# A change to a kernel

A Trainium2 kernel in raw Bass. Each change is traced through the code before it is run; then its result is given, and at the end why.

## The inputs

From the reference program:

~~~python
D_MODEL = 1024
BATCH = 1
SEQ = 256
DEPTH = 1
MEM_LEN = 256
ATT_HEADS = 8
ATT_HEAD_DIM = 64
ATT_WIDTH = ATT_HEADS * ATT_HEAD_DIM
MOBA_BLOCK = 256
MOBA_TOPK = 3
QUERY_CHUNK = 32
REL_BUCKETS = 32
REL_MAX_DIST = 128
CONV_WIDTH = D_MODEL // 2
CONV_K = 3
XATT_HEADS = 4
XATT_HEAD_DIM = 128
XATT_WIDTH = XATT_HEADS * XATT_HEAD_DIM
N_BRANCH = 3
N_EXPERTS = 32
TOP_K = 4
D_EXPERT = D_MODEL
SWIGLU_LIMIT = 7.0
SWIGLU_ALPHA = 1.702
ROUTE_BLOCK = 128
EPS = 1e-5
NEG = -1e30
IN_COLS = 3 * ATT_WIDTH + 3 * CONV_WIDTH + XATT_WIDTH + N_BRANCH * D_MODEL
kernel_name = "hybrid_moba_shortconv_xattn_moe"
_drawn_inputs = setup_inputs
def setup_inputs(seed: int = 0) -> dict:
    key = jax.random.key(seed)
    ks = jax.random.split(key, 24)
    f32 = jnp.float32
    L = DEPTH
    def nrm(k, shape, fan_in):
        return jax.random.normal(k, shape, f32) * (fan_in ** -0.5)
    def gain(k, shape):
        return 1.0 + 0.05 * jax.random.normal(k, shape, f32)
    return {
        "x": jax.random.normal(ks[0], (BATCH, SEQ, D_MODEL), f32),
        "mem": jax.random.normal(ks[1], (BATCH, MEM_LEN, D_MODEL), f32),
        "rel_bias": 0.3 * jax.random.normal(ks[2], (REL_BUCKETS, ATT_HEADS), f32),
        "norm_mix_g": gain(ks[3], (L, D_MODEL)),
        "w_in": nrm(ks[4], (L, D_MODEL, IN_COLS), D_MODEL),
        "b_gate": 0.1 * jax.random.normal(ks[5], (L, N_BRANCH, D_MODEL), f32),
        "conv_w": nrm(ks[6], (L, CONV_K, CONV_WIDTH), CONV_K),
        "norm_mem_g": gain(ks[7], (L, D_MODEL)),
        "w_mem_kv": nrm(ks[8], (L, D_MODEL, 2 * XATT_WIDTH), D_MODEL),
        "w_br_att": nrm(ks[9], (L, ATT_WIDTH, D_MODEL), ATT_WIDTH),
        "w_br_conv": nrm(ks[10], (L, CONV_WIDTH, D_MODEL), CONV_WIDTH),
        "w_br_xatt": nrm(ks[11], (L, XATT_WIDTH, D_MODEL), XATT_WIDTH),
        "w_out": nrm(ks[12], (L, D_MODEL, D_MODEL), D_MODEL),
        "norm_ffn_g": gain(ks[13], (L, D_MODEL)),
        "w_router": nrm(ks[14], (L, D_MODEL, N_EXPERTS), D_MODEL),
        "b_router": 0.01 * jax.random.normal(ks[15], (L, N_EXPERTS), f32),
        "w_gu": nrm(ks[16], (L, N_EXPERTS, D_MODEL, 2 * D_EXPERT), D_MODEL),
        "b_gu": 0.01 * jax.random.normal(ks[17], (L, N_EXPERTS, 2 * D_EXPERT), f32),
        "w_down": nrm(ks[18], (L, N_EXPERTS, D_EXPERT, D_MODEL), D_EXPERT),
        "b_down": 0.01 * jax.random.normal(ks[19], (L, N_EXPERTS, D_MODEL), f32),
        "norm_final_g": gain(ks[20], (D_MODEL,)),
    }
def setup_inputs(seed=0):
    import zlib
    import numpy as np
    out = dict(_drawn_inputs(seed))
    spreads = {}
    factors = {'norm_mem_g': 3.748, 'b_router': 3.136, 'b_gu': 8.0, 'b_down': 8.0}
    for name, (base, spread) in spreads.items():
        noise = np.random.default_rng([zlib.crc32(name.encode()), seed]).standard_normal(out[name].shape)
        drawn = base * np.exp(spread * noise) if base else spread * noise
        out[name] = __import__('jax').numpy.asarray(drawn.astype(out[name].dtype))
    for name, factor in factors.items():
        out[name] = (out[name] * factor).astype(out[name].dtype)
    return out
~~~

## The kernel

This version passes the check below. Parts that the changes do not touch are left out, as marked.

~~~python
import concourse.bass as bass
from concourse import mybir
import numpy as np
import math
from contextlib import ExitStack
P = 128
D = 1024
S = 256
M = 256
ATT_H, ATT_D = 8, 64
X_H, X_D = 4, 128
CONV = 512
E = 32
TOPK = 4
BUCKETS = 32
MAX_DIST = 128
EPS = 1e-5
NEG = -1e30
LIMIT = 7.0
ALPHA = 1.702
F = D
KC = D // P
TT = S // P
SLOTS = 64
PASSES = S // SLOTS
STEPS = PASSES * E
TOEP = 3 * P - 1
RING = 16
PIECE = 2048
DRING = 4
QA, KA, VA, CB, CC, CU, QX, GL = 0, 512, 1024, 1536, 2048, 2560, 3072, 3584
PROJ = ([("w_mem_kv", 256 * j) for j in (2, 3, 0, 1)]
        + [("w_in", col + 256 * j) for col in (QA, KA, VA, CC, CU, QX, CB) for j in range(2)])
BRANCHES = [(1, "w_br_conv"), (0, "w_br_att"), (2, "w_br_xatt")]
GROUPS = [(b, w, half) for b, w in BRANCHES for half in range(2)]
N_PROJ = len(PROJ)
FIRST_HEAD = N_PROJ - ATT_H
N_MIX = N_PROJ + 3 * len(GROUPS) + 4
FIRST_CONV = PROJ.index(("w_in", CU))
HEADS = ATT_H + X_H
MIX_RING = 8
LAST_PIECE_SLOT = 12
def merged_tile(n):
    return GROUPS[n // 2][2] * 4 + (n % 2) * 2
def mixer_slot(p):
    return LAST_PIECE_SLOT if p == N_MIX - 1 else (p + 1 - (N_MIX - MIX_RING)) % MIX_RING
def mixer_loads(p):
    return sum(mixer_slot(q) == mixer_slot(p) for q in range(p + 1))
def loads_before(slot):
    return sum(mixer_slot(q) == slot for q in range(N_MIX))
C_ID, C_TRI, C_SLOT, C_HALF, C_PICK = 0, P, 2 * P, 3 * P, 4 * P
C_KEPT = C_PICK + STEPS + 1
def shape_constants():
# ... lines 54 to 57 left out
    c[:, C_SLOT:C_SLOT + P] = np.tile(np.arange(1, SLOTS + 1), 2)[None]
# ... lines 59 to 72 left out
def trunk_layer(nc, a, out, scratch):
    ctx = ExitStack()
    with ctx:
        build(nc, a, out, scratch, ctx)
def build(nc, a, out, scratch, ctx):
# ... lines 78 to 81 left out
    ALU = mybir.AluOpType
    ACT = mybir.ActivationFunctionType
    AX = mybir.AxisListType
    def sb(name, shape, dt=fp32):
        return nc.alloc_sbuf_tensor(name, shape, dt)
    at_of = {}
    def region(name, shape):
        tensor = sb(name, shape)
        at_of[name] = nc.sbuf_base - 4 * math.prod(shape[1:])
        return tensor
    def rounded(name, shape, where, at):
        return nc.alloc_sbuf_tensor_at(name, shape, fp32r, offset=at_of[where] + 4 * at)
    ring = region("ring", [P, RING, PIECE])
    dring = region("dring", [P, DRING, PIECE])
# ... lines 96 to 105 left out
                                   offset=at_of["region_r"] + 4 * 5384)
    cols = sb("cols", [P, 60])
    zero = sb("zero", [P, 2])
    stats = sb("stats", [P, 3, HEADS, 2])
    norm = sb("norm", [P, 4, 8])
    more_i32 = sb("more_i32", [1, 1], i32)
    ident = consts[:, C_ID:C_ID + P]
    before = consts[:, C_TRI:C_TRI + P]
    slot_no = consts[:, C_SLOT:C_SLOT + P]
    half_of = consts[:, C_HALF:C_HALF + P]
    pick = consts[:, C_PICK:C_KEPT]
    g_mix, g_mem, g_ffn = cols[:, 0:8], cols[:, 8:16], cols[:, 16:24]
    b_gate = cols[:, 24:48]
    conv_w = cols[:, 48:60]
    top, negtop, sums = stats[:, 0], stats[:, 1], stats[:, 2]
    w_high = [rounded(f"w_high{n}", [P, PIECE], "ring", (13 + n) * PIECE) for n in range(3)]
    w_low = [rounded(f"w_low{n}", [P, PIECE], "ring", n * PIECE) for n in range(LAST_PIECE_SLOT + 1)]
    hT = dring[:, 0, :].rearrange("p (c t) -> p c t", c=KC)
    hT_low = rounded("hT_low", [P, KC, S], "dring", 0)
    hT_high = rounded("hT_high", [P, KC, S], "dring", PIECE)
    memT = dring[:, 2, :].rearrange("p (c t) -> p c t", c=KC)
    memT_low = rounded("memT_low", [P, KC, M], "dring", 2 * PIECE)
    memT_high = rounded("memT_high", [P, KC, M], "dring", 3 * PIECE)
    qk = dring[:, 2, :].rearrange("p (c t) -> p c t", c=8)
    y_att_high = rounded("y_att_high", [P, 4, S], "dring", 2 * PIECE)
    y_att_low = rounded("y_att_low", [P, 4, S], "dring", 2 * PIECE + 1024)
    merged = dring[:, 3, :].rearrange("p (c t) -> p c t", c=KC)
    merged_low = rounded("merged_low", [P, KC, S], "dring", 3 * PIECE)
    merged_high = rounded("merged_high", [P, KC, S], "region_r", 0)
    mem_nat = region_x[:, :].rearrange("p (t d) -> p t d", t=TT)
    qx = region_x[:, 0:1024].rearrange("p (c t) -> p c t", c=X_H)
    kx = region_x[:, 1024:2048].rearrange("p (c t) -> p c t", c=X_H)
    y_x_high = rounded("y_x_high", [P, X_H, S], "region_x", 0)
    y_x_low = rounded("y_x_low", [P, X_H, S], "region_x", 1024)
    x2 = mem_nat
    x_nat = region_h[:, :].rearrange("p (t d) -> p t d", t=TT)
    probs = [region_h[:, 512 * n:512 * n + 512] for n in range(2)]
    probsT = [region_h[:, 1024 + 512 * n:1024 + 512 * n + 512] for n in range(2)]
    x_again = x_nat
# ... lines 145 to 149 left out
    bias = region_r[:, 0:2048].rearrange("p (h k) -> p h k", h=ATT_H)[:, :, ::-1]
# ... lines 151 to 156 left out
    sig = [region_r[:, 5128 + 512 * n:5640 + 512 * n] for n in range(2)]
# ... lines 158 to 193 left out
    bank = [nc.alloc_psum_tensor(f"bank{n}", [P, 512], fp32) for n in range(8)]
    acc = [bank[0:2], bank[2:4]]
    gate_ps, lin_ps, tr_ps, y_ps = bank[4], bank[5], bank[6], bank[7]
    def sem(name):
        return ctx.enter_context(nc.semaphore(name))
# ... lines 199 to 209 left out
    pieces_used, downs_used = sem("pieces_used"), sem("downs_used")
# ... lines 211 to 220 left out
    conv_high, conv_parts, y_att_high_ready = sem("conv_high"), sem("conv_parts"), sem("y_att_high_ready")
    merged_high_ready, merged_parts = sem("merged_high_ready"), sem("merged_parts")
    x_rstd_ready = sem("x_rstd_ready")
    cols_sb, dist_sb, mean_done, normed = sem("cols_sb"), sem("dist_sb"), sem("mean_done"), sem("normed")
    proj_sb, att_scores_read, top_ready = sem("proj_sb"), sem("att_scores_read"), sem("top_ready")
    probs_ready, merged_sb, x2_sb, h2_sb = sem("probs_ready"), sem("merged_sb"), sem("x2_sb"), sem("h2_sb")
    x2T_sb, logit_parts_sb, w_rt_ready, counting_ready = sem("x2T_sb"), sem("logit_parts_sb"), sem("w_rt_ready"), sem("counting_ready")
    h2_scale_ready, place_ready = sem("h2_scale_ready"), sem("place_ready")
    best_ready, mask_sb, weights_sb, wexpT_sb = sem("best_ready"), sem("mask_sb"), sem("weights_sb"), sem("wexpT_sb")
    passes_ready = sem("passes_ready")
    gat_ready, sca_ready, sel_ready, xg_sb = sem("gat_ready"), sem("sca_ready"), sem("sel_ready"), sem("xg_sb")
    g_ready, up_read, hid_half, hid_ready = sem("g_ready"), sem("up_read"), sem("hid_half"), sem("hid_ready")
    scaT_sb, y_ready = sem("scaT_sb"), sem("y_ready")
    fin_sb, gained_out, dve_step = sem("fin_sb"), sem("gained_out"), sem("dve_step")
    last_half_squared = sem("last_half_squared")
    last_slot_in, y_first_half, scale_ready, scaled = sem("last_slot_in"), sem("y_first_half"), sem("scale_ready"), sem("scaled")
    x2T_copied = sem("x2T_copied")
    sq_done, root_done, exp_done, probsT_sb = sem("sq_done"), sem("root_done"), sem("exp_done"), sem("probsT_sb")
    y_att_sb, gates_sb, router_exp = sem("y_att_sb"), sem("gates_sb"), sem("router_exp")
    sig_ready, hidT_sb, w_slot_ready, y_high = sem("sig_ready"), sem("hidT_sb"), sem("w_slot_ready"), sem("y_high")
    block = ctx.enter_context(nc.Block())
    @block.sync
    def _(sp):
        def mixer_piece(p, src, chunks):
            if p >= MIX_RING:
                sp.wait_ge(pieces_used, p - MIX_RING + 1)
            q = mixer_slot(p)
            sp.dma_start(ring[:, q, :].rearrange("p (c n) -> p c n", c=chunks), src).then_inc(piece_in[q], 16)
        def up_chunks(expert, slot, c, n):
            m, k = c // 4, c % 4
            sp.dma_start(ring[:, slot:slot + n, :].rearrange("p k n -> p (k n)"),
                         a["w_gu"][0, bass.ds(expert, 1), m * 512:(m + 1) * 512, :]
                         .rearrange("e (p k) n -> p (e k n)", k=4)[:, k * PIECE:(k + n) * PIECE]).then_inc(piece_in[slot], 16)
        sp.dma_start(consts[:, 0:P], a["consts"][:, 0:P]).then_inc(ident_in, 16)
        first = ring[:, mixer_slot(0), :].rearrange("p (c n) -> p c n", c=KC)
        first_src = a["w_mem_kv"][0, :, PROJ[0][1]:PROJ[0][1] + 256].rearrange("(c p) n -> p c n", p=P)
        for t in range(TT):
# ... lines 258 to 284 left out
        def expert_up(expert, slot0, uses, n=4):
            for c in range(0, KC, n):
                sp.wait_ge(pieces_used, uses + c + n - 1)
                up_chunks(expert, slot0 + c, c, n)
        def down_slots(expert, j, n):
            m, k = j // 2, j % 2
            sp.dma_start(dring[:, j:j + n, :].rearrange("p k n -> p (k n)"),
                         a["w_down"][0, bass.ds(expert, 1), m * 512:(m + 1) * 512, :]
                         .rearrange("e (p k) n -> p (e k n)", k=4)[:, k * PIECE:(k + n) * PIECE]).then_inc(down_in[j], 16)
        def expert_down(expert, uses, n=2):
            for j in range(0, DRING, n):
                sp.wait_ge(downs_used, uses + j + n - 1)
                down_slots(expert, j, n)
        sp.wait_ge(pieces_used, N_PROJ + 12)
        down_slots(0, 2, 1)
        for c in range(0, KC, 2):
            sp.wait_ge(pieces_used, N_MIX - MIX_RING + 1 + c)
            up_chunks(1, c, c, 2)
            if c == 2:
                down_slots(0, 0, 1)
                down_slots(0, 1, 1)
        up_chunks(0, 14, 6, 2)
        sp.wait_ge(pieces_used, N_MIX)
        up_chunks(0, 12, 4, 2)
        down_slots(0, 3, 1)
        sp.wait_ge(passes_ready, 1)
        more = sp.value_load(more_i32[0:1, 0:1], min_val=0, max_val=PASSES - 1)
        for expert, slot0 in ((2, 8), (3, 0)):
            for c in range(KC):
                sp.wait_ge(pieces_used, N_MIX + (expert - 2) * KC + c + 1)
                up_chunks(expert, slot0 + c, c, 1)
        expert_down(1, 1)
        for c, n in ((0, 1), (1, 1), (2, 1), (3, 1), (4, 2), (6, 2)):
            sp.wait_ge(pieces_used, N_MIX - RING + 33 + c + n - 1)
            up_chunks(4, 8 + c, c, n)
        expert_down(2, 5)
# ... lines 321 to 328 left out
        def half_up(expert, h):
            sp.wait_ge(pieces_used, ups + expert * KC + 4 * h + 3)
            up_chunks(expert, 8 * (1 - expert % 2) + 4 * h, 4 * h, 4)
        for expert in range(E - 10, E - 5):
# ... lines 333 to 340 left out
        expert_up(E - 2, 8, ups + (E - 2) * KC, 2)
        sp.wait_ge(pieces_used, more * (KC * E) + (KC * (E - 2) + N_MIX))
        sp.dma_start(b_down, a["b_down"][0]).then_inc(b_down_in, 16)
        expert_down(E - 3, downs + (E - 3) * DRING)
        for c, n in ((0, 2), (2, 2), (4, 2), (6, 1), (7, 1)):
            sp.wait_ge(pieces_used, ups + (E - 1) * KC + c + n - 1)
            up_chunks(E - 1, c, c, n)
        expert_down(E - 2, downs + (E - 2) * DRING, 1)
# ... lines 349 to 353 left out
        for k, landed in ((2, down_in[DRING - 1]), (3, last_slot_in)):
            sp.dma_start(dring[:, DRING - 1, (k - 2) * D:(k - 1) * D], last_rows[:, k, :]).then_inc(landed, 16)
        sp.dma_start(gain_out, a["norm_final_g"].unsqueeze(0).broadcast_to([P, D])).then_inc(final_gain_in, 16)
        for half in range(2):
# ... lines 358 to 363 left out
    def _(pool):
        pool.wait_ge(dist_sb, 1)
        pool.dma_start(scratch[:, 0:TOEP], bias_of_dist).then_inc(scratch_out, 16)
        pool.wait_ge(scratch_out, 16)
        pool.dma_start(region_r[:, 0:2048].rearrange("p (h k) -> p h k", h=ATT_H), bass.AP(scratch.tensor, 0, [[1, P], [384, ATT_H], [1, 2 * P]])).then_inc(bias_in, 16)
        pool.wait_ge(conv_parts, 2)
        pool.dma_start(b_gu, a["b_gu"]).then_inc(b_gu_in, 16)
        pool.wait_ge(merged_sb, 2 * len(GROUPS))
        pool.dma_start(w_rt, a["w_router"][0].rearrange("(c p) e -> p c e", p=P)).then_inc(router_in, 16)
        pool.dma_start(b_rt, a["b_router"].broadcast_to([P, E])).then_inc(router_in, 16)
        pool.dma_start(g_fours.rearrange("p (m k) -> p m k", k=4),
                       bass.AP(a["rows"].tensor, 16 * P, [[4, P], [512, 2], [1, 4]])).then_inc(g_fours_in, 16)
    @block.scalar
    def _(act):
# ... lines 378 to 381 left out
        def square_sums(src, into, n, t):
            act.activation(into[:, t, :], src[:, t, :], ACT.Square, accum_out=norm[:, n, t:t + 1]).then_inc(sq_done, 1)
        def root(n):
            act.wait_ge(mean_done, n + 2)
            act.activation(norm[:, n, 4:6], norm[:, n, 2:4], ACT.Sqrt).then_inc(root_done, 1)
        def w_high_part(p):
            if p >= N_MIX:
                return
            q = mixer_slot(p)
            act.wait_ge(piece_in[q], 16 * mixer_loads(p))
            if p >= 3:
                act.wait_ge(pieces_used, p - 2)
            act.activation(w_high[p % 3][:, :], ring[:, q, :], ACT.Copy).then_inc(w_high_ready, 1)
        def act_high_part(u, src, dst):
            act.wait_ge(gained, u + 1)
            t, half = u % 4 // 2, u % 2
            cut = (slice(None), slice(4 * half, 4 * half + 4), slice(t * P, (t + 1) * P))
            act.activation(dst[cut], src[cut], ACT.Copy).then_inc(act_high, 1)
        def w_high_half_part(half, ready):
            cut = slice(half * 1024, half * 1024 + 1024)
            act.activation(w_high[0][:, cut], ring[:, mixer_slot(0), cut], ACT.Copy).then_inc(ready, 1)
# ... lines 403 to 436 left out
        def probsT_copy(hh):
            act.wait_ge(probsT_done, hh + 1)
            n = 384 if hh < ATT_H else 512
            act.activation(probsT[hh % 2][:, 0:n], bank[4][:, 0:n], ACT.Copy).then_inc(probsT_sb, 1)
        def pv_high(hh):
            if hh < ATT_H and hh % 2 == 0:
                return
            u, dst = ((hh // 2, y_att_high[:, hh // 2, :]) if hh < ATT_H else
                      (hh - ATT_H // 2, y_x_high[:, hh - ATT_H, :]))
            act.wait_ge(pv_done, u + 1)
            act.activation(dst, bank[5][:, 0:256], ACT.Copy).then_inc(y_att_high_ready, 1)
        def heads(j):
            if 0 <= j - 3 < ATT_H:
                pv_high(j - 3)
            if 0 <= j - 2 < HEADS:
                probsT_copy(j - 2)
            if ATT_H <= j - 3 < HEADS:
                pv_high(j - 3)
            if 0 <= j < HEADS:
                exp(j)
        for p in range(N_PROJ):
            if p == 2:
                for u in range(4):
                    act_high_part(4 + u, hT, hT_high)
            if p:
                w_high_part(p + 3)
            if PROJ[p][0] == "w_in" and CB <= PROJ[p][1] < CC:
                k = (PROJ[p][1] - CB) // P
                act.wait_ge(proj_sb, p + 1)
                act.activation(y_conv_high[:, k:k + 2, :], y_conv[:, k:k + 2, :], ACT.Copy).then_inc(conv_high, 1)
            heads(p - FIRST_HEAD)
        def sigmoid(n):
            b, _, half = GROUPS[n // 2]
            act.wait_ge(pieces_used, N_PROJ + 3 * (n // 2) + n % 2 + 1)
            if n >= 2:
                act.wait_ge(merged_sb, n - 1)
            for k in range(2):
                tile = b * 8 + half * 4 + (n % 2) * 2 + k
                last = act.activation(sig[n % 2][:, k * 256:k * 256 + 256], bank[n % 2][:, k * 256:k * 256 + 256],
                                      ACT.Sigmoid, bias=b_gate[:, tile:tile + 1])
            last.then_inc(gates_sb, 1)
        def merged_high_part(n):
            if n < 8:
                return
            tile = merged_tile(n)
            act.wait_ge(merged_sb, n + 1)
            act.activation(merged_high[:, tile:tile + 2, :], merged[:, tile:tile + 2, :], ACT.Copy)\
                .then_inc(merged_high_ready, 1)
        for g in range(len(GROUPS)):
            p = N_PROJ + 3 * g
            sigmoid(2 * g)
            w_high_part(p + 3)
            heads(ATT_H + 2 * g)
            sigmoid(2 * g + 1)
            w_high_part(p + 4)
            heads(ATT_H + 2 * g + 1)
            merged_high_part(2 * g)
            w_high_part(p + 5)
# ... lines 495 to 522 left out
        def sigmoid_of(s):
            act.wait_ge(g_ready, s + 1)
            act.activation(sg, g_sb, ACT.Sigmoid, scale=ALPHA).then_inc(sig_ready, 1)
        def hidden(s):
            act.wait_ge(hidT_done, s + 1)
            act.activation(hidT, tr_ps[:, :], ACT.Copy).then_inc(hidT_sb, 1)
        def slots(s, ps):
            act.wait_ge(scaT_done, s + 1)
            act.wait_ge(y_ready, s + 1)
            act.activation(unused, ps[:, 0:TT * P], ACT.Copy, accum_out=w_slot).then_inc(w_slot_ready, 1)
        def weighted_high(s, ps):
            act.wait_ge(downs_used, (s + 1) * DRING)
            act.wait_ge(w_slot_ready, s + 1)
            act.activation(y_parts[0:64, 0:512], ps[0:64, :], ACT.Copy, scale=w_slot[0:64, :]).then_inc(y_high, 1)
            act.activation(y_parts[64:128, 512:1024], ps[64:128, :], ACT.Copy, scale=w_slot[64:128, :])\
                .then_inc(y_high, 1)
        def one_expert(s):
            hidden(s)
            slots(s, y_ps)
            sigmoid_of(s + 1)
            weighted_high(s, y_ps)
# ... lines 544 to 578 left out
    def _(dve):
        steps = [0]
        def link(ins):
            steps[0] += 1
            ins.then_inc(dve_step, 1)
            dve.wait_ge(dve_step, steps[0])
# ... lines 585 to 588 left out
        def rstd(n):
            if n:
                dve.wait_ge(sq_done, TT * n)
            dve.tensor_scalar(norm[:, n, 2:4], norm[:, n, 0:2], 1.0 / D, EPS, ALU.mult, ALU.add).then_inc(mean_done, 1)
            dve.wait_ge(root_done, n + 1)
            ins = dve.reciprocal(norm[:, n, 6:8], norm[:, n, 4:6])
# ... lines 595 to 601 left out
        def with_gain(ps, gain, dst, half, t, done):
            g4 = gain[:, 4 * half:4 * half + 4].unsqueeze(2).broadcast_to([P, 4, P])
            dve.tensor_tensor(dst[:, 4 * half:4 * half + 4, t * P:(t + 1) * P],
                              ps[:, :].rearrange("p (c t) -> p c t", c=4), g4, ALU.mult).then_inc(done, 1)
        dve.wait_ge(cols_done, 1)
        dve.tensor_copy(cols[:, :], bank[2][:, 0:60]).then_inc(cols_sb, 1)
        def act_low_part(u, src, high, low):
            dve.wait_ge(act_high, u + 1)
            t, half = u % 4 // 2, u % 2
            cut = (slice(None), slice(4 * half, 4 * half + 4), slice(t * P, (t + 1) * P))
            dve.tensor_tensor(low[cut], src[cut], high[cut].bitcast(fp32), ALU.subtract).then_inc(hT_parts, 1)
        def w_low_part(p):
            if p >= N_MIX:
                return
            q = mixer_slot(p)
            dve.wait_ge(w_high_ready, p + 1)
            dve.tensor_tensor(w_low[q][:, :], ring[:, q, :], w_high[p % 3][:, :].bitcast(fp32), ALU.subtract)\
                .then_inc(w_low_ready, 1)
        def first_gain(u):
            dve.wait_ge(hT_done, u + 1)
            with_gain(bank[4 + u], g_mem, memT, u % 2, u // 2, gained)
        def w_low_half_part(half, high, low):
            cut = slice(half * 1024, half * 1024 + 1024)
            dve.wait_ge(high, 1)
            dve.tensor_tensor(w_low[mixer_slot(0)][:, cut], ring[:, mixer_slot(0), cut], w_high[0][:, cut].bitcast(fp32),
                              ALU.subtract).then_inc(low, 1)
# ... lines 628 to 638 left out
        for half, (high, low) in enumerate(((second_high_half, second_low_half), (w_high_ready, w_low_ready))):
            cut = slice(half * 1024, half * 1024 + 1024)
            dve.wait_ge(high, half + 1)
            dve.tensor_tensor(w_low[mixer_slot(1)][:, cut], ring[:, mixer_slot(1), cut], w_high[1][:, cut].bitcast(fp32),
                              ALU.subtract).then_inc(low, 1)
        for t in range(TT):
            dve.wait_ge(mem_in[t], 16)
# ... lines 646 to 648 left out
        def projection(u):
            dve.wait_ge(pieces_used, u + 1)
            ps = bank[u % 2][:, :].rearrange("p (k t) -> p k t", k=2)
            name, col = PROJ[u]
# ... lines 653 to 671 left out
            elif col >= CU:
                k = (col - CU) // P
                dve.wait_ge(proj_sb, u - 1)
                ins = dve.tensor_tensor(z[:, k:k + 2, 2:], ps, z[:, k:k + 2, 2:], ALU.mult)
            elif col >= CC:
                k = (col - CC) // P
                ins = dve.tensor_copy(z[:, k:k + 2, 2:], ps)
            else:
                k = (col - CB) // P
                ins = dve.tensor_tensor(y_conv[:, k:k + 2, :], ps, y_conv[:, k:k + 2, :], ALU.mult)
            ins.then_inc(proj_sb, 1)
            if name == "w_in" and col >= CU:
                dve.wait_ge(proj_sb, u + 1)
                c = u - FIRST_CONV
                link(dve.tensor_scalar(y_conv[:, c, :], z[:, c, 0:S], conv_w[:, c:c + 1], None, ALU.mult))
# ... lines 687 to 690 left out
        def head_top(hh):
            dve.wait_ge(scores_done, hh + 1)
            ps, pr = bank[2 + hh % 2], probs[hh % 2]
            if hh < ATT_H:
                if hh == 0:
                    dve.wait_ge(bias_in, 16)
                if hh >= 2:
                    dve.wait_ge(probsT_done, hh - 1)
                dve.scalar_tensor_tensor(pr[:, 0:256], ps[:, 0:256], ATT_D ** -0.5, bias[:, hh, :], ALU.mult, ALU.add)
                dve.scalar_tensor_tensor(pr[:, 256:384], ps[:, 256:384], ATT_D ** -0.5, bias[:, hh, 128:256],
                                         ALU.mult, ALU.add).then_inc(att_scores_read, 1)
                dve.wait_ge(att_scores_read, hh + 1)
                dve.tensor_reduce(top[:, hh, 0:1], pr[:, 0:256], AX.X, ALU.max)
                link(dve.tensor_reduce(top[:, hh, 1:2], pr[:, 256:384], AX.X, ALU.max))
                scale = 1.0
            else:
                link(dve.tensor_reduce(top[:, hh, :], ps[:, :].rearrange("p (t k) -> p t k", t=TT), AX.X, ALU.max))
                scale = X_D ** -0.5
            dve.tensor_scalar(negtop[:, hh, :], top[:, hh, :], -scale, None, ALU.mult).then_inc(top_ready, 1)
        def head_norm(hh):
            dve.wait_ge(exp_done, hh + 1)
            link(dve.reciprocal(top[:, hh, :], sums[:, hh, :]))
            pr = probs[hh % 2]
            cuts = (slice(0, 256), slice(256, 384 if hh < ATT_H else 512))
            for n, cut in enumerate(cuts):
                last = dve.tensor_scalar(pr[:, cut], pr[:, cut], top[:, hh, n:n + 1], None, ALU.mult)
            last.then_inc(probs_ready, 1)
        def pv_low(hh):
            if hh < ATT_H and hh % 2 == 0:
                return
            u = hh // 2 if hh < ATT_H else hh - ATT_H // 2
            high, low, k = (y_att_high, y_att_low, hh // 2) if hh < ATT_H else (y_x_high, y_x_low, hh - ATT_H)
            dve.wait_ge(y_att_high_ready, u + 1)
            dve.tensor_tensor(low[:, k, :], bank[5][:, 0:256], high[:, k, :].bitcast(fp32), ALU.subtract)\
                .then_inc(y_att_sb, 1)
        def heads_before(j):
            if 0 <= j - 4 < HEADS:
                pv_low(j - 4)
            if 0 <= j - 1 < HEADS:
                head_norm(j - 1)
        def conv_low(k):
            dve.wait_ge(conv_high, k // 2 + 1)
            dve.tensor_tensor(y_conv_low[:, k:k + 2, :], y_conv[:, k:k + 2, :],
                              y_conv_high[:, k:k + 2, :].bitcast(fp32), ALU.subtract).then_inc(conv_parts, 1)
# ... lines 735 to 737 left out
        for t in range(TT):
            dve.tensor_scalar(rstd_diag[:, t, :], ident, norm[:, 0, 6 + t:7 + t], None, ALU.mult).then_inc(diag_ready, 1)
        rstd(1)
        dve.wait_ge(x_rstd_ready, 1)
        for t in range(TT):
            dve.tensor_scalar(x_nat[:, t, :], x_nat[:, t, :], norm[:, 1, 6 + t:7 + t], None, ALU.mult).then_inc(normed, 1)
        dve.wait_ge(dist_done, 1)
        dve.tensor_copy(bias_of_dist, bank[3][0:ATT_H, 0:TOEP]).then_inc(dist_sb, 1)
        for p in range(N_PROJ):
            heads_before(p - FIRST_HEAD)
            if p:
                projection(p)
            if p >= FIRST_HEAD:
                head_top(p - FIRST_HEAD)
            if p == 2:
                for u in range(4):
                    dve.wait_ge(hT_done, 4 + u + 1)
                    with_gain(bank[4 + u], g_mix, hT, u % 2, u // 2, gained)
                    if u:
                        act_low_part(4 + u - 1, hT, hT_high, hT_low)
                act_low_part(7, hT, hT_high, hT_low)
            w_low_part(p + 3)
            if p == N_PROJ - 1:
                conv_low(0)
        def combine(n):
            g = n // 2
            tile = merged_tile(n)
            dst = merged[:, tile:tile + 2, :].rearrange("p c t -> p (c t)")
            dve.wait_ge(gates_sb, n + 1)
            if n % 2:
                dve.wait_ge(pieces_used, N_PROJ + 3 * g + 3)
            else:
                dve.wait_ge(branch_done, g + 1)
            if g < 2:
                dve.tensor_tensor(dst, bank[6 + n % 2][:, :], sig[n % 2], ALU.mult).then_inc(merged_sb, 1)
            else:
                link(dve.tensor_tensor(sig[n % 2], bank[6 + n % 2][:, :], sig[n % 2], ALU.mult))
                dve.wait_ge(merged_sb, n)
                dve.tensor_tensor(dst, dst, sig[n % 2], ALU.add).then_inc(merged_sb, 1)
        def merged_low_part(n):
            if n < 8:
                return
            tile = merged_tile(n)
            dve.wait_ge(merged_high_ready, n - 7)
            dve.tensor_tensor(merged_low[:, tile:tile + 2, :], merged[:, tile:tile + 2, :],
                              merged_high[:, tile:tile + 2, :].bitcast(fp32), ALU.subtract).then_inc(merged_parts, 1)
        heads_before(ATT_H)
        for g in range(len(GROUPS)):
            p = N_PROJ + 3 * g
            for u in range(2):
                j = ATT_H + 2 * g + u
                if j < HEADS:
                    head_top(j)
                if u == 0:
                    w_low_part(p + 3)
                heads_before(j + 1)
                if u == 0:
                    if g == 0:
                        conv_low(2)
                    w_low_part(p + 4)
                    combine(2 * g)
            merged_low_part(2 * g)
            combine(2 * g + 1)
            w_low_part(p + 5)
            merged_low_part(2 * g + 1)
        w_low_part(N_MIX - 1)
        dve.wait_ge(b_gu_in, 16)
        dve.tensor_copy(b_parts[0:64, :], b_gu[0:64, :])
        link(dve.tensor_copy(y_parts[64:128, :], b_gu[64:128, :]))
        link(dve.tensor_tensor(b_parts[64:128, :], b_gu[64:128, :], y_parts[64:128, :].bitcast(fp32), ALU.subtract))
        dve.wait_ge(router_in, 32)
        dve.tensor_tensor(w_rt, w_rt, g_ffn.unsqueeze(2).broadcast_to([P, KC, E]), ALU.mult).then_inc(w_rt_ready, 1)
        dve.wait_ge(consts_in, 16)
        dve.tensor_copy(counting[:, 0, :], before).then_inc(counting_ready, 1)
        def bias_selector(s):
            dve.tensor_scalar(sel[:, :], half_of, pick[:, bass.ds(s, 1)], None, ALU.mult).then_inc(sel_ready, 1)
        bias_selector(0)
        link(dve.memset(zero[:, :], 0.0))
# ... lines 816 to 820 left out
        for t in range(TT):
            for half in range(2):
                if 2 * t + half < 3:
                    dve.wait_ge(mixed_done, 2 * t + half + 1)
                else:
                    dve.wait_ge(pieces_used, N_MIX)
                cut = slice(half * 512, half * 512 + 512)
                dve.tensor_tensor(x2[:, t, cut], bank[2 + 2 * t + half][:, :], x_again[:, t, cut], ALU.add).then_inc(x2_sb, 1)
        for u in range(2):
            dve.wait_ge(x2T_done, u + 3)
# ... lines 831 to 846 left out
        dve.tensor_tensor(mask[:, :, :], others, logit, ALU.not_equal).then_inc(mask_sb, 1)
        dve.tensor_scalar(small[:, 0:2], best[:, :, 0], -1.0, None, ALU.mult).then_inc(best_ready, 1)
        dve.wait_ge(mask_sb, 1)
        dve.wait_ge(rank_done, 1)
        dve.scalar_tensor_tensor(place[:, :, 0:E], bank[7][:, 0:TT * E].rearrange("p (t e) -> p t e", t=TT), 1.0,
                                 mask[:, :, :], ALU.add, ALU.mult).then_inc(place_ready, 1)
        dve.wait_ge(place_ready, 1)
        def gather_matrices(s):
            dve.tensor_tensor(gat.rearrange("p t (k s) -> p t k s", k=2),
                              slot_no[:, 0:SLOTS].unsqueeze(1).unsqueeze(1).broadcast_to([P, TT, 2, SLOTS]),
                              place[:, :, bass.ds(s, 2)].unsqueeze(3).broadcast_to([P, TT, 2, SLOTS]),
                              ALU.is_equal).then_inc(gat_ready, 1)
        def gathered_half(ps, n, half):
            dve.tensor_tensor(xg[n][:, 4 * half:4 * half + 4, :], ps[:, :].rearrange("p (c s) -> p c s", c=4),
                              g_fours[:, 4 * half:4 * half + 4].unsqueeze(2).broadcast_to([P, 4, 2 * SLOTS]), ALU.mult)\
                .then_inc(xg_sb, 1)
        def scatter_matrix(s):
            for t in range(TT):
                last = dve.tensor_scalar(sca[:, t, :], slot_no, place[:, t, bass.ds(s, 1)], wexp[:, t, bass.ds(s, 1)],
                                         ALU.is_equal, ALU.mult)
            last.then_inc(sca_ready, 1)
# ... lines 868 to 874 left out
        def first_quarter(n):
            if n % 2:
                dve.wait_ge(gathered, n // 2 + 1)
            else:
                dve.wait_ge(first_gathered, n // 2 + 1)
            dve.tensor_tensor(xg[0][:, 2 * n:2 * n + 2, :],
                              (tr_ps, y_ps)[n % 2][:, 0:2 * P].rearrange("p (c s) -> p c s", c=2),
                              g_fours[:, 2 * n:2 * n + 2].unsqueeze(2).broadcast_to([P, 2, 2 * SLOTS]), ALU.mult)\
                .then_inc(xg_sb if n % 2 else first_xg_sb, 1)
# ... lines 884 to 897 left out
        last = dve.memset(place[:, :, STEPS:], -1.0)
# ... lines 899 to 903 left out
        def activations(s):
            dve.wait_ge(pieces_used, (s + 1) * KC + N_MIX)
            dve.tensor_scalar(g_sb, gate_ps[:, :], LIMIT, None, ALU.min).then_inc(g_ready, 1)
            dve.tensor_scalar(hid, lin_ps[:, :], LIMIT, -LIMIT, ALU.min, ALU.max).then_inc(up_read, 1)
            dve.wait_ge(g_ready, s + 1)
            dve.wait_ge(up_read, s + 2)
            dve.scalar_tensor_tensor(hid, hid, 1.0, g_sb, ALU.add, ALU.mult).then_inc(hid_half, 1)
            dve.wait_ge(hid_half, s + 1)
            dve.wait_ge(sig_ready, s + 1)
            dve.tensor_tensor(hid_by_row, hid_fours, sg_fours, ALU.mult).then_inc(hid_ready, 1)
        def transposed_slots(s, u, ps):
            dve.wait_ge(w_slot_ready, s + 1)
            dve.tensor_scalar(scaT[u % 2][:, :, :].rearrange("p t s -> p (t s)"), ps[:, 0:TT * P], 0.0, None,
                              ALU.not_equal).then_inc(scaT_sb, 1)
        def weighted_low(s, ps):
            dve.wait_ge(downs_used, (s + 1) * DRING)
            dve.wait_ge(y_high, s * 2 + 1)
            dve.scalar_tensor_tensor(y_parts[64:128, 0:512], ps[0:64, :], w_slot[0:64, :],
                                     y_parts[0:64, 0:512].bitcast(fp32), ALU.mult, ALU.subtract)\
                .then_inc(y_first_half, 1)
            dve.wait_ge(y_high, s * 2 + 2)
            dve.scalar_tensor_tensor(y_parts[0:64, 512:1024], ps[64:128, :], w_slot[64:128, :],
                                     y_parts[64:128, 512:1024].bitcast(fp32), ALU.mult, ALU.subtract)\
                .then_inc(y_ready, 1)
# ... lines 928 to 975 left out
    def _(pe):
        mm, transpose = pe.matmul, pe.transpose
        def parts(p, chunks, whole=True):
            if whole:
                pe.wait_ge(w_low_ready, p + 1)
            return [w.rearrange("p (c n) -> p c n", c=chunks) for w in (w_high[p % 3][:, :], w_low[mixer_slot(p)][:, :])]
        def product(dst, lhsT, rhs, at_l, at_r, first, last):
            for n, (l, r) in enumerate(((0, 0), (0, 1), (1, 0))):
                ins = mm(dst, lhsT[l][at_l], rhs[r][at_r], start=first and n == 0, stop=last and n == 2)
            return ins
        def transposed(src, u, out_bank, done):
            t, half = u // 2, u % 2
            for c in range(4):
                last = transpose(out_bank[:, c * P:(c + 1) * P], src[:, t, (4 * half + c) * P:(4 * half + c + 1) * P], ident)
            last.then_inc(done, 1)
# ... lines 991 to 1002 left out
        def first_projection():
            high, low = [w.rearrange("p (c n) -> p c n", c=KC) for w in (w_high[0][:, :], w_low[mixer_slot(0)][:, :])]
            for k in range(2):
                dst, cut = bank[0][:, k * 256:k * 256 + 256], slice(k * P, k * P + P)
                for half in range(2):
# ... lines 1008 to 1018 left out
                    for c in cs:
                        last = mm(dst, memT_high[:, c, cut], low[:, c, :], start=False, stop=(c == KC - 1))
            last.then_inc(pieces_used, 1)
        def projection(u):
            if u >= 2:
                pe.wait_ge(proj_sb, u - 1)
            if u == 1:
                pe.wait_ge(second_low_half, 1)
# ... lines 1027 to 1030 left out
            for k in range(2):
                dst, cut = bank[u % 2][:, k * 256:k * 256 + 256], slice(k * P, k * P + P)
                for c in range(KC):
# ... lines 1034 to 1037 left out
                    last = product(dst, lhsT, rhs, narrow, wide, c == 0, c == KC - 1)
            last.then_inc(pieces_used, 1)
        def scores_of_two(u):
            if u:
                pe.wait_ge(att_scores_read, 2 * u)
            else:
                pe.wait_ge(proj_sb, FIRST_HEAD)
            two = [(bank[2 + n], qk[64 * n:64 * n + 64, u, :], qk[64 * n:64 * n + 64, 4 + u, :]) for n in range(2)]
            for dst, q, k in two:
                mm(dst[:, 0:256], q[:, P:2 * P], k, start=True, stop=True)
            for dst, q, k in two:
                mm(dst[:, 256:384], q[:, 0:P], k[:, 0:P], start=True, stop=True).then_inc(scores_done, 1)
        def scores(hh):
            if hh < ATT_H + 2:
                pe.wait_ge(att_scores_read, hh - 1)
            else:
                pe.wait_ge(exp_done, hh - 1)
            for t in range(TT):
                last = mm(bank[2 + hh % 2][:, t * 256:t * 256 + 256], qx[:, hh - ATT_H, t * P:(t + 1) * P],
                          kx[:, hh - ATT_H, :], start=True, stop=True)
            last.then_inc(scores_done, 1)
        def probs_transposed(hh):
            pe.wait_ge(probs_ready, hh + 1)
            if hh:
                pe.wait_ge(probsT_sb, hh)
            pr, dst = probs[hh % 2], bank[4]
            moves = ([(0, 256), (128, 0), (256, 128)] if hh < ATT_H else
                     [(k * 256 + t * P, t * 256 + k * P) for k in range(2) for t in range(TT)])
            for to, at in moves:
                last = transpose(dst[:, to:to + P], pr[:, at:at + P], ident)
            last.then_inc(probsT_done, 1)
        def values_of_two(u):
            pe.wait_ge(probsT_sb, 2 * u + 2)
            if u:
                pe.wait_ge(y_att_sb, u)
            for at, wide, k in ((0, 256, 0), (P, P, 1)):
                for n in range(2):
                    hh = 2 * u + n
                    last = mm(bank[5][64 * n:64 * n + 64, at:256], v_att[:, k, 64 * hh:64 * hh + 64],
                              probsT[n][:, 256 * k:256 * k + wide], start=(k == 0), stop=(k == 1))
            last.then_inc(pv_done, 1)
        def values(hh):
            x = hh - ATT_H
            pe.wait_ge(probsT_sb, hh + 1)
            pe.wait_ge(y_att_sb, hh - ATT_H // 2)
            for k in range(2):
                last = mm(bank[5][:, 0:256], vx[:, k, x * P:(x + 1) * P], probsT[hh % 2][:, k * 256:k * 256 + 256],
                          start=(k == 0), stop=(k == 1))
            last.then_inc(pv_done, 1)
        def heads(j):
            if 0 <= j < ATT_H:
                if j % 2 == 0:
                    scores_of_two(j // 2)
            elif ATT_H <= j < HEADS:
                scores(j)
            if 4 <= j < ATT_H + 4 and j % 2 == 0:
                values_of_two((j - 4) // 2)
            if 0 <= j - 2 < HEADS:
                probs_transposed(j - 2)
            if ATT_H <= j - 3 < HEADS:
                values(j - 3)
        first_projection()
        pe.wait_ge(table_in, 16)
        mm(bank[3][0:ATT_H, 0:TOEP], table, hot, start=True, stop=True).then_inc(dist_done, 1)
        for p in range(N_PROJ):
            if p == 4:
                pe.wait_ge(hT_parts, 8)
            if p:
                projection(p)
            if p == 2:
                pe.wait_ge(cols_sb, 1)
                pe.wait_ge(diag_ready, TT)
                mm(bank[2][:, 0:256], all_ones, rstd_diag.rearrange("p t m -> p (t m)"), start=True, stop=True)\
                    .then_inc(rstd_row_done, 1)
                pe.wait_ge(gained, 4)
                for u in range(4):
                    pe.wait_ge(normed, u // 2 + 1)
                    transposed(x_nat, u, bank[4 + u], hT_done)
            heads(p - FIRST_HEAD)
        def gate_logits(n):
            w = parts(N_PROJ + 3 * (n // 2) + n % 2, KC)
            if n < 2:
                pe.wait_ge(proj_sb, N_PROJ - 1 + n)
            else:
                pe.wait_ge(gates_sb, n - 1)
            for k in range(2):
                for c in range(KC):
                    last = product(bank[n % 2][:, k * 256:k * 256 + 256], w, (hT_high, hT_low),
                                   (slice(None), c, slice(k * P, (k + 1) * P)), (slice(None), c, slice(0, S)),
                                   c == 0, c == KC - 1)
            last.then_inc(pieces_used, 1)
        def branch(g, second):
            b = GROUPS[g][0]
            w = parts(N_PROJ + 3 * g + 2, 4)
            y = {1: (y_conv_high, y_conv_low), 0: (y_att_high, y_att_low), 2: (y_x_high, y_x_low)}[b]
            if b == 1:
                pe.wait_ge(conv_parts, 2)
            else:
                pe.wait_ge(y_att_sb, ATT_H // 2 + (X_H if b == 2 else 0))
            if g:
                pe.wait_ge(merged_sb, 2 * g - 1 + second)
            for k in range(2):
                at = (2 * second + k) * P
                for c in range(4):
                    last = product(bank[6 + second][:, k * 256:k * 256 + 256], w, y,
                                   (slice(None), c, slice(at, at + P)), (slice(None), c, slice(0, S)), c == 0, c == 3)
            last.then_inc(pieces_used if second else branch_done, 1)
        for g in range(len(GROUPS)):
            gate_logits(2 * g)
# ... lines 1147 to 1154 left out
        for j in range(4):
# ... lines 1156 to 1160 left out
            for n, (k, t, half) in enumerate(order):
# ... lines 1162 to 1165 left out
                if j == 3 and n in (1, 3, 5):
                    last.then_inc(mixed_done, 1)
            last.then_inc(pieces_used, 1)
        def scatter(n, t, stop):
            for half in range(2):
                last = mm(acc[t][half][:, :], scaT[n][:, t, :], y_parts[:, half * 512:half * 512 + 512], start=False, stop=stop)
            return last
        def logit_parts_of(t):
            pe.wait_ge(x2T_sb if t else x2T_copied, 2)
            for c in range(KC):
                at = 32 * (c % 4)
                last = mm(bank[6 + t][at:at + 32, 0:P], w_rt[:, c, :], x2T[:, c, t * P:(t + 1) * P],
                          start=(c < 4), stop=(c >= 4))
            last.then_inc(logit_parts_done, 1)
        pe.wait_ge(merged_sb, 12)
        pe.wait_ge(gates_sb, 12)
        for u in range(4):
            pe.wait_ge(x2_sb, u + 1)
# ... lines 1184 to 1192 left out
        def bias_rows(k):
            mm((gate_ps, lin_ps)[k][:, :], sel[:, :], b_parts[:, k * 512:k * 512 + 512], start=True, stop=False)
        def start_sum(t, half):
            mm(acc[t][half][:, :], ident, x2[:, t, half * 512:half * 512 + 512], start=True, stop=False)
# ... lines 1197 to 1205 left out
        mm(bank[7][:, 2 * E:3 * E], ones, mask[:, 0, :], start=True, stop=False)
        mm(bank[7][:, 2 * E:3 * E], ones, mask[:, 1, :], start=False, stop=True).then_inc(rank_done, 1)
        start_sum(0, 1)
        def gather(ps, half):
            for c in range(4):
                for t in range(TT):
                    at = (4 * half + c) * P
                    last = mm(ps[:, c * P:(c + 1) * P], h2[:, t, at:at + P], gat[:, t, :],
                              start=(t == 0), stop=(t == TT - 1))
            last.then_inc(gathered, 1)
        def gather_quarter(n):
            for c in range(2):
                for t in range(TT):
                    at = (2 * n + c) * P
                    last = mm((tr_ps, y_ps)[n % 2][:, c * P:(c + 1) * P], h2[:, t, at:at + P], gat[:, t, :],
                              start=(t == 0), stop=(t == TT - 1))
            last.then_inc(gathered if n % 2 else first_gathered, 1)
        def second_quarter():
            pe.wait_ge(passes_ready, 1)
            gather_quarter(1)
        def third_quarter():
            pe.wait_ge(h2_sb, 2 * TT)
            gather_quarter(2)
# ... lines 1229 to 1232 left out
        def begin(s):
            pe.wait_ge(up_read, s + 1)
            pe.wait_ge(sel_ready, s + 1)
            bias_rows(0)
            bias_rows(1)
        def up(i, u, last_one, between, first=False):
            s = i * 4 + u
            slot0 = 8 if u % 2 == 0 else 0
            for c in range(KC):
# ... lines 1242 to 1254 left out
                for k, ps in enumerate((gate_ps, lin_ps)):
                    for half in range(2):
                        last = mm(ps[64 * half:64 * half + 64, :], xg[u // 2][:, c, 64 * (u % 2):64 * (u % 2) + 64],
                                  ring[:, slot0 + c, k * F + half * 512:k * F + half * 512 + 512],
                                  start=False, stop=(c == KC - 1))
                last.then_inc(pieces_used, 1)
                if c in between:
                    between[c]()
        def hidden_transposed(s, halves):
            pe.wait_ge(hid_ready, s + 1)
            pe.wait_ge(xg_sb, s + halves)
            for c in range(4):
                last = transpose(tr_ps[:, c * P:(c + 1) * P], g_sb[:, c * P:(c + 1) * P], ident)
            last.then_inc(hidT_done, 1)
        def slots_transposed(s, ps):
            pe.wait_ge(sca_ready, s + 1)
            for t in range(TT):
                last = transpose(ps[:, t * P:(t + 1) * P], sca[:, t, :], ident)
            last.then_inc(scaT_done, 1)
        def scatter_of(s, n):
            pe.wait_ge(y_ready, s + 2)
            pe.wait_ge(scaT_sb, s + 2)
            for t in range(TT):
                scatter(n, t, False)
        def small_products(i, u, halves=3):
            s = i * 4 + u
            hidden_transposed(s, halves)
            pe.wait_ge(y_ready, s + 1)
            slots_transposed(s, y_ps)
            scatter_of(s - 1, (u + 1) % 2)
# ... lines 1285 to 1305 left out
        def next_half(i, u):
            if u % 2 == 0:
                pe.wait_ge(gat_ready, i * 2 + (u // 2 + 2))
            gather(tr_ps, u % 2)
# ... lines 1310 to 1312 left out
        def first_small_products():
            hidden_transposed(0, 2)
            pe.wait_ge(y_ready, 1)
            slots_transposed(0, y_ps)
        def next_first_half():
            pe.wait_ge(hidT_sb, 2)
            next_half(0, 0)
# ... lines 1320 to 1330 left out
        def one_expert(i, u):
            s = i * 4 + u
            nxt = (i, u + 1) if u < 3 else (i + 1, 0)
            up(*nxt, False, {2: lambda: small_products(i, u)})
            down(s, 0)
            begin(s + 2)
            next_half(*nxt)
# ... lines 1338 to 1370 left out
_INS = ["x", "mem", "rel_bias", "norm_mix_g", "w_in", "b_gate", "conv_w", "norm_mem_g", "w_mem_kv",
        "w_br_att", "w_br_conv", "w_br_xatt", "w_out", "norm_ffn_g", "w_router", "b_router",
        "w_gu", "b_gu", "w_down", "b_down", "norm_final_g"]
def kernel(**inputs):
# ... lines 1375 to 1388 left out
    for name, value in given.items():
        arrays[f"in_{name}_dram"] = value
        args[name] = nc.dram_tensor(f"in_{name}_dram", value.shape, _mybir.dt.from_np(value.dtype), kind="ExternalInput").ap()
    out = nc.dram_tensor("out_0_dram", (1, S, D), _mybir.dt.float32, kind="ExternalOutput").ap()
    scratch = nc.dram_tensor("bias_scratch", [ATT_H, 384], _mybir.dt.float32, kind="Internal").ap()
# ... lines 1394 to 1397 left out
~~~

## The check

Each version is built for the chip and then run in the instruction-level simulator with its race detector on. The run must end, and the outputs must be finite and agree with the reference within bounds. A version can fail by a data race, a semaphore race, a deadlock, NaN or inf, wrong values, a read of memory that it has not written, or a refusal by the build. The simulator fills memory that was never written with NaN and refuses most reads of bytes that still belong to an earlier tile.

## Change 1, to the kernel above

~~~diff
--- before.py
+++ after.py
@@ -121,8 +121,8 @@
     w_high = [rounded(f"w_high{n}", [P, PIECE], "ring", (13 + n) * PIECE) for n in range(3)]
     w_low = [rounded(f"w_low{n}", [P, PIECE], "ring", n * PIECE) for n in range(LAST_PIECE_SLOT + 1)]
     hT = dring[:, 0, :].rearrange("p (c t) -> p c t", c=KC)
-    hT_low = rounded("hT_low", [P, KC, S], "dring", 0)
-    hT_high = rounded("hT_high", [P, KC, S], "dring", PIECE)
+    hT_both = rounded("hT_both", [P, 2, KC, S], "dring", 0)
+    hT_low, hT_high = hT_both[:, 0], hT_both[:, 1]
     memT = dring[:, 2, :].rearrange("p (c t) -> p c t", c=KC)
     memT_low = rounded("memT_low", [P, KC, M], "dring", 2 * PIECE)
     memT_high = rounded("memT_high", [P, KC, M], "dring", 3 * PIECE)
@@ -236,6 +236,7 @@
     last_slot_in, y_first_half, scale_ready, scaled = sem("last_slot_in"), sem("y_first_half"), sem("scale_ready"), sem("scaled")
     x2T_copied = sem("x2T_copied")
     sq_done, root_done, exp_done, probsT_sb = sem("sq_done"), sem("root_done"), sem("exp_done"), sem("probsT_sb")
+    gate_half_done, gate_summed = sem("gate_half_done"), sem("gate_summed")
     y_att_sb, gates_sb, router_exp = sem("y_att_sb"), sem("gates_sb"), sem("router_exp")
     sig_ready, hidT_sb, w_slot_ready, y_high = sem("sig_ready"), sem("hidT_sb"), sem("w_slot_ready"), sem("y_high")
     block = ctx.enter_context(nc.Block())
@@ -467,13 +468,11 @@
             heads(p - FIRST_HEAD)
         def sigmoid(n):
             b, _, half = GROUPS[n // 2]
-            act.wait_ge(pieces_used, N_PROJ + 3 * (n // 2) + n % 2 + 1)
-            if n >= 2:
-                act.wait_ge(merged_sb, n - 1)
+            act.wait_ge(gate_summed, 2 * n + 2)
             for k in range(2):
                 tile = b * 8 + half * 4 + (n % 2) * 2 + k
-                last = act.activation(sig[n % 2][:, k * 256:k * 256 + 256], bank[n % 2][:, k * 256:k * 256 + 256],
-                                      ACT.Sigmoid, bias=b_gate[:, tile:tile + 1])
+                cut = slice(k * 256, k * 256 + 256)
+                last = act.activation(sig[n % 2][:, cut], sig[n % 2][:, cut], ACT.Sigmoid, bias=b_gate[:, tile:tile + 1])
             last.then_inc(gates_sb, 1)
         def merged_high_part(n):
             if n < 8:
@@ -759,6 +758,16 @@
             w_low_part(p + 3)
             if p == N_PROJ - 1:
                 conv_low(0)
+        def gate_sum(n):
+            for k in range(2):
+                if k:
+                    dve.wait_ge(pieces_used, N_PROJ + 3 * (n // 2) + n % 2 + 1)
+                else:
+                    dve.wait_ge(gate_half_done, n + 1)
+                    if n >= 2:
+                        dve.wait_ge(merged_sb, n - 1)
+                dve.tensor_reduce(sig[n % 2][:, k * 256:k * 256 + 256],
+                                  bank[k][:, :].rearrange("p (h t) -> p t h", h=2), AX.X, ALU.add).then_inc(gate_summed, 1)
         def combine(n):
             g = n // 2
             tile = merged_tile(n)
@@ -786,6 +795,8 @@
             p = N_PROJ + 3 * g
             for u in range(2):
                 j = ATT_H + 2 * g + u
+                if u == 0:
+                    gate_sum(2 * g)
                 if j < HEADS:
                     head_top(j)
                 if u == 0:
@@ -794,6 +805,7 @@
                 if u == 0:
                     if g == 0:
                         conv_low(2)
+                    gate_sum(2 * g + 1)
                     w_low_part(p + 4)
                     combine(2 * g)
             merged_low_part(2 * g)
@@ -1116,16 +1128,20 @@
             heads(p - FIRST_HEAD)
         def gate_logits(n):
             w = parts(N_PROJ + 3 * (n // 2) + n % 2, KC)
-            if n < 2:
-                pe.wait_ge(proj_sb, N_PROJ - 1 + n)
-            else:
-                pe.wait_ge(gates_sb, n - 1)
             for k in range(2):
+                if n == 0:
+                    pe.wait_ge(proj_sb, N_PROJ - 1 + k)
+                else:
+                    pe.wait_ge(gate_summed, 2 * n - 1 + k)
+                cut = slice(k * P, (k + 1) * P)
                 for c in range(KC):
-                    last = product(bank[n % 2][:, k * 256:k * 256 + 256], w, (hT_high, hT_low),
-                                   (slice(None), c, slice(k * P, (k + 1) * P)), (slice(None), c, slice(0, S)),
-                                   c == 0, c == KC - 1)
-            last.then_inc(pieces_used, 1)
+                    order = ("both", "low") if c == 0 else ("low", "both")
+                    for part in order:
+                        if part == "both":
+                            last = mm(bank[k][:, :], w[0][:, c, cut], hT_both[:, :, c, :], start=(c == 0), stop=(c == KC - 1))
+                        else:
+                            last = mm(bank[k][:, 256:512], w[1][:, c, cut], hT_high[:, c, :], start=False, stop=False)
+                last.then_inc(pieces_used if k else gate_half_done, 1)
         def branch(g, second):
             b = GROUPS[g][0]
             w = parts(N_PROJ + 3 * g + 2, 4)
~~~

### Trace

1. The diff in order.
- `hT_low` and `hT_high` become halves of one fp32r view `hT_both` [P, 2, 8, 256] at dring offset 0.
- Two new semaphores are added: `gate_half_done` and `gate_summed`.
- ACT: `sigmoid(n)` waits on `gate_summed` and works in place on `sig[n % 2]`. Its `pieces_used` and `merged_sb` waits go.
- DVE: new `gate_sum(n)` reduces bank[0] and bank[1] into the halves of `sig[n % 2]`, and is called twice per group.
- PE: `gate_logits` puts product k in all of bank[k]. Its waits become `proj_sb` or `gate_summed`.

2. Bytes of `hT_both`. KC*S = 8*256 = 2048 = PIECE, so index 0 covers floats 0..2047 and index 1 covers 2048..4095. These are the old places of low and high. `act_high_part` and `act_low_part` still write through these names with three-dimensional cuts, and `pe.wait_ge(hT_parts, 8)` at p == 4 precedes every gate read. Reloading of dring slots 0 and 1 is tied to `pieces_used` >= 40-8+1+2 = 35. The last gate piece is index 18+15+1 = 34, which brings the count to 35. The view is written before it is read and is not overwritten early.

3. Arithmetic of one k. For c = 0, "both" multiplies w_high by `hT_both[:, :, 0, :]`, a [P, 2, 256] operand with strides 2048 and 1, giving 512 moving columns. Columns 0..255 get w_high*hT_low and 256..511 get w_high*hT_high. "low" then adds w_low*hT_high at 256..511. For c = 1..7 the order is low, then both. The two halves together hold the same three terms that `product` made.

4. Does `start` clear something it should not? The c = 0 "both" has start=True over the full 512 columns and comes first; all later matmuls have start False. The Trainium skill's PSUM page says first_mm clears bits over the whole 2 KiB bank on the written quadrants, and later matmuls add where bits are set. All 512 columns were just set, so the narrower matmul adds. The final c = 7 "both" carries stop=True over all columns. The 512 fp32 columns exactly fill one bank, which is legal. The output is written [P, 512] while the moving operand is [P, 2, 256]. Element counts agree; whether the builder insists on equal dimensions is not shown, a small residual risk.

5. The reduction. `bank[k][:, :].rearrange("p (h t) -> p t h", h=2)` is [P, 256, 2] with last step 256, and AX.X gives [P, 256], low plus high. It has one PSUM input, fp32, and an fp32 SBUF output in region_r. VectorE may read PSUM with such a step. Half k of `sig` receives tile k, which is the layout the bias loop and `combine` expect.

6. Bank reuse. N_PROJ = 18. For n = 0: k = 0 waits `proj_sb` 17, so projections 0..16 are evacuated and bank 0 (projection 16) is free. k = 1 waits 18, freeing bank 1 from projection 17. For n = 1: k = 0 waits `gate_summed` 1 and k = 1 waits 2, which are the two sums of n = 0. For n = 11: waits are 21 and 22, the sums of n = 10. PE writes bank[1] while DVE reads bank[0], which are different banks. In the other direction, `gate_sum` k = 0 waits `gate_half_done` n+1, and k = 1 waits `pieces_used` 18+3*(n//2)+n%2+1. These are 19 for n = 0, 20 for n = 1 and 35 for n = 11, each matching the increment on the second product.

7. Who uses banks 0 and 1 afterwards? PE waits `gates_sb` 12 before the x2 transposes. `sigmoid(11)` waits `gate_summed` 24, so all sums have finished.

8. The `sig` buffer. DVE writes it, ACT waits `gate_summed` 2n+2 (both halves of n), rewrites it and raises `gates_sb`, and `combine(n)` waits `gates_sb` n+1. Can `gate_sum(n)` overwrite what `combine(n-2)` still reads on the same engine? Its first half waits `merged_sb` n-1, reached when combine(0..n-2) completed; for g >= 2 that covers the product stored back into `sig`. The second half follows the same wait. For n = 0 and 1 the first writer is now DVE, after PE reached the gate products. Another tensor sits at region_r 5384, inside sig[0]'s 5128..5639, and its name is left out. PE queue order puts every projection before `gate_half_done`, and the old ACT write had no further wait. Nothing printed reads those bytes later in the mixer without `sig`.

9. Is there a cycle through the moved work, g = 0? DVE has finished the projection loop and `heads_before(8)`, which needs `exp_done` 8 from ACT's last projection trip. `gate_sum(0)` needs only `gate_logits(0)`, whose `w_low_ready` 19 came from the projection loop (pieces to 20). DVE then does `head_top(8)`, `w_low_part(21)` and `heads_before(9)`. The last needs `y_att_high_ready` 3 and `exp_done` 9, both from ACT `heads(8)`, after `sigmoid(0)` with `gate_summed` 2 already met. `gate_sum(1)` then needs `gate_logits(1)`: w_low 20 is present and `gate_summed` 1 and 2 are met. The PE lines between are left out, but `heads(9)` on PE needs only `att_scores_read` 8 and `probs_ready` 8, already given, so either placement proceeds.

10. Middle group g = 1. `gate_sum(2)` waits `merged_sb` 1, and `combine(0)` is earlier on DVE. `gate_logits(2)` needs `gate_summed` 3 and 4, from `gate_sum(1)`, and w_low 22, from group 0. ACT's `w_high_part(23)` needs `pieces_used` 21, the second branch of group 0, which needs `conv_parts` 2. `conv_low(2)` stands before `gate_sum(1)`. `gate_sum(3)` waits `merged_sb` 2, so combines 0 and 1 suffice and not `combine(2)`, which follows it. No circle forms.

11. Last group g = 5. `gate_sum(11)` waits `merged_sb` 10, given by combines 0..9, and stands before `combine(10)`. ACT `merged_high_part(10)` follows `sigmoid(11)`, which needs `gate_summed` 24, already issued ahead of `combine(10)` and `merged_low_part(10)`. ACT reaches it and DVE is released.

12. Semaphore sources: `gate_summed` is raised only by DVE reductions, `gate_half_done` only by PE. Every threshold is a count from one engine in order, so different increments cannot meet a wait.

13. Weighing. No certain fault was found. The riskiest new access is DVE overwriting `sig[n % 2]` with the raw sums; `dve.wait_ge(merged_sb, n - 1)` closes it, and `gate_summed` 2n-1+k closes bank reuse. What remains is acceptance of the three-dimensional moving operand and the left-out PE order. The forecast is a pass.

Verdict before the run: it passes the check (chance of passing: 84 in 100).

### Result

The version passed the check. It also gave the right result on a Trainium2 chip.

## Why change 1 passed

A near version read memory that it had not written, or went out of bounds:

~~~text
RuntimeError: Attempt to read data for sbuf tensor hT_both_72 (id: 42) accessed memory that's potentially conflicting with
  - hT_low_70 (line 93, 
~~~

From that version to this one:

~~~diff
--- before.py
+++ after.py
@@ -122,7 +122,6 @@
     w_low = [rounded(f"w_low{n}", [P, PIECE], "ring", n * PIECE) for n in range(LAST_PIECE_SLOT + 1)]
     hT = dring[:, 0, :].rearrange("p (c t) -> p c t", c=KC)
-    hT_low = rounded("hT_low", [P, KC, S], "dring", 0)
-    hT_high = rounded("hT_high", [P, KC, S], "dring", PIECE)
     hT_both = rounded("hT_both", [P, 2, KC, S], "dring", 0)
+    hT_low, hT_high = hT_both[:, 0], hT_both[:, 1]
     memT = dring[:, 2, :].rearrange("p (c t) -> p c t", c=KC)
     memT_low = rounded("memT_low", [P, KC, M], "dring", 2 * PIECE)
~~~

The easiest place to break was ownership of the `hT_both` bytes. The new matmul reads `hT_both[:, :, c, :]`, a [P, 2, 256] operand spanning both parts. ACT and DVE write those parts through `hT_high` and `hT_low` in `act_high_part` and `act_low_part`.

In this version `hT_low, hT_high = hT_both[:, 0], hT_both[:, 1]` makes both names views of one allocation, so the writes and the wide read belong to the same tensor. The places are unchanged: KC*S = 2048 = PIECE, so low starts at float 0 of `dring` and high at 2048.

The near version kept `rounded("hT_low", ...)` and `rounded("hT_high", ...)` as separate allocations on the same bytes. Its message says that reading `hT_both_72` touched memory potentially conflicting with `hT_low_70`, which names the pair. The deciding rule comes from that message: in most reads, this matmul's among them, bytes last written as one allocated tensor may not be read as another. It is the checker's bookkeeping. The near version's addresses are the same, so harm on a chip is unlikely, but it was not run there.

The sums are kept by the first c = 0 matmul. It has `start=True` over all 512 columns, and every later one adds. The PSUM skill page's rule supports the narrower add on columns 256 to 511.

The trace in hindsight. Step 2 decided it: the writers reach `hT_both` through its own slices and fill both halves before the read. It checked places and order, but did not say that separate allocations at those places would be refused; step 13 ranked another access as riskiest. Step 9 is false in "`heads(9)` on PE needs only `att_scores_read` 8 and `probs_ready` 8": `probs_transposed(7)` also waits `probsT_sb` 7, given by `probsT_copy(6)` in ACT's `heads(8)`. The conclusion stands. Step 9 also rested on left-out PE lines, and step 8 on an unnamed tensor at 5384. The pass settles the doubt of step 4, a [P, 2, 256] moving operand into [P, 512], and shows that the left-out PE order does not deadlock.

To carry over. When a matmul is widened to read two neighbouring buffers as one operand, check that the writers use slices of the very allocation being read. Equal byte offsets under separately allocated names do not satisfy this checker.
